# A change to a kernel

A Trainium2 kernel in Tile. Each change is traced through the code before it is run; then its result is given, and at the end why.

## The inputs

From the reference program:

~~~python
D_MODEL = 1024
BATCH = 1
SEQ = 1024
DEPTH = 2
N_A_LAYERS = DEPTH // 2
N_B_LAYERS = DEPTH - N_A_LAYERS
M_EXPAND = 2
M_D_INNER = M_EXPAND * D_MODEL
M_HEADDIM = 64
M_HEADS = M_D_INNER // M_HEADDIM
M_GROUPS = 4
M_D_STATE = 128
M_D_CONV = 4
M_CHUNK = 128
M_CONV_DIM = M_D_INNER + 2 * M_GROUPS * M_D_STATE
M_IN_DIM = 2 * M_D_INNER + 2 * M_GROUPS * M_D_STATE + M_HEADS
SB_HEAD_DIM = 64
SB_HEADS = D_MODEL // SB_HEAD_DIM
SB_WIDTH = SB_HEADS * SB_HEAD_DIM
SB_BLOCK = 128
EPS = 1e-6
kernel_name = 'yoco_mamba2_stickbreaking_adaln'
_drawn_inputs = setup_inputs
def setup_inputs(seed: int = 0) -> dict:
    key = jax.random.key(seed)
    ks = jax.random.split(key, 24)
    f32 = jnp.float32
    def nrm(k, shape, fan_in, mult=1.0):
        return jax.random.normal(k, shape, f32) * (mult * fan_in ** -0.5)
    def gain(k, shape):
        return 1.0 + 0.05 * jax.random.normal(k, shape, f32)
    def small(k, shape):
        return 0.01 * jax.random.normal(k, shape, f32)
    x = jax.random.normal(ks[0], (BATCH, SEQ, D_MODEL), f32)
    c = jax.random.normal(ks[1], (BATCH, D_MODEL), f32)
    ada_w = nrm(ks[2], (DEPTH, D_MODEL, 3 * D_MODEL), D_MODEL, 0.5)
    ada_b = small(ks[3], (DEPTH, 3 * D_MODEL))
    norm_g = gain(ks[4], (DEPTH, D_MODEL))
    m_in_w = nrm(ks[5], (N_A_LAYERS, D_MODEL, M_IN_DIM), D_MODEL)
    m_conv_w = nrm(ks[6], (N_A_LAYERS, M_D_CONV, M_CONV_DIM), M_D_CONV)
    m_conv_b = small(ks[7], (N_A_LAYERS, M_CONV_DIM))
    dt0 = jnp.exp(jax.random.uniform(ks[8], (N_A_LAYERS, M_HEADS), f32,
                                     np.log(1e-3).astype(np.float32), np.log(1e-1).astype(np.float32)))
    m_dt_bias = dt0 + jnp.log(-jnp.expm1(-dt0))
    m_a_log = jnp.log(jax.random.uniform(ks[9], (N_A_LAYERS, M_HEADS), f32, 1.0, 16.0))
    m_d = 1.0 + 0.1 * jax.random.normal(ks[10], (N_A_LAYERS, M_HEADS), f32)
    m_norm_g = gain(ks[11], (N_A_LAYERS, M_D_INNER))
    m_out_w = nrm(ks[12], (N_A_LAYERS, M_D_INNER, D_MODEL), M_D_INNER)
    kv_ada_w = nrm(ks[13], (D_MODEL, 2 * D_MODEL), D_MODEL, 0.5)
    kv_ada_b = small(ks[14], (2 * D_MODEL,))
    kv_norm_g = gain(ks[15], (D_MODEL,))
    kv_w = nrm(ks[16], (D_MODEL, 2 * SB_WIDTH), D_MODEL)
    sb_in_w = nrm(ks[17], (N_B_LAYERS, D_MODEL, 2 * SB_WIDTH), D_MODEL)
    sb_out_w = nrm(ks[18], (N_B_LAYERS, SB_WIDTH, D_MODEL), SB_WIDTH)
    final_g = gain(ks[19], (D_MODEL,))
    return {'x': x, 'c': c, 'ada_w': ada_w, 'ada_b': ada_b, 'norm_g': norm_g,
            'm_in_w': m_in_w, 'm_conv_w': m_conv_w, 'm_conv_b': m_conv_b,
            'm_dt_bias': m_dt_bias, 'm_a_log': m_a_log, 'm_d': m_d,
            'm_norm_g': m_norm_g, 'm_out_w': m_out_w,
            'kv_ada_w': kv_ada_w, 'kv_ada_b': kv_ada_b, 'kv_norm_g': kv_norm_g, 'kv_w': kv_w,
            'sb_in_w': sb_in_w, 'sb_out_w': sb_out_w, 'final_g': final_g}
def setup_inputs(seed=0):
    import zlib
    import numpy as np
    out = dict(_drawn_inputs(seed))
    spreads = {}
    factors = {'ada_b': 4.536,
     'm_conv_b': 8.0,
     'm_d': 2.99,
     'm_norm_g': 3.998,
     'kv_ada_b': 8.0,
     'kv_norm_g': 7.829}
    for name, (base, spread) in spreads.items():
        noise = np.random.default_rng([zlib.crc32(name.encode()), seed]).standard_normal(out[name].shape)
        drawn = base * np.exp(spread * noise) if base else spread * noise
        out[name] = __import__('jax').numpy.asarray(drawn.astype(out[name].dtype))
    for name, factor in factors.items():
        out[name] = (out[name] * factor).astype(out[name].dtype)
    return out
~~~

## The kernel

This version passes the check below. Parts that the changes do not touch are left out, as marked.

~~~python
from contextlib import ExitStack
import numpy as np
import concourse.bacc as _bacc
import concourse.bass as bass
import concourse.tile as _tile
from concourse import mybir
from concourse._compat import with_exitstack
from concourse.bass_utils import run_bass_kernel_spmd as _run
from concourse.masks import make_identity
F32 = mybir.dt.float32
F32R = mybir.dt.float32r
AF = mybir.ActivationFunctionType
# ... lines 13 to 15 left out
P = 128
D = 1024
T = 1024
ND = D // P
NH = 2
HT = T // NH
DI = 2048
G = 4
HPG = 8
NC_ = T // P
CPH = HT // P
EPS = 1e-6
# ... lines 28 to 33 stand in the diff
for _n, _w in (("b_sh0", 8), ("b_sc0", 8), ("b_ga0", 8), ("b_kvsh", 8), ("b_kvsc", 8),
               ("b_sh1", 8), ("b_sc1", 8), ("b_ga1", 8), ("g0", 8), ("g1", 8), ("gkv", 8),
               ("gfin", 8), ("gm", 16), ("cw", 96), ("cb", 24), ("dsk", 16), ("dtb", 32),
               ("alog", 32)):
    VEC[_n] = (_o, _w)
    _o += _w
NV = _o
def f(ap):
    return ap.bitcast(F32)
@with_exitstack
def tile_trunk(ctx, tc, xT, c, vec, ada0, adar, wxbc, wwave, wdt, wz, wmo, wk, wv, wq, wqz, wso, out,
               dbg=None):
    nc = tc.nc
    V, S, Q, E, Y = nc.vector, nc.scalar, nc.gpsimd, nc.tensor, nc.sync
    def pool(es, name, bufs=1, **kw):
        return es.enter_context(tc.tile_pool(name=name, bufs=bufs, reuse_waits="tile", **kw))
    const = pool(ctx, "const")
    ident = const.tile([P, P], F32, name="ident")
# ... lines 52 to 60 stand in the diff
    def vv(n, i=None, m=1):
        o, w = VEC[n]
        if i is None:
            return vt[:, o:o + w]
        return vt[:, o + i:o + i + m]
    c_d = tc.dram_tile([8, P], F32, name="c_d")
    xs_d = [tc.dram_tile([6, P, T], F32, name=f"xs_d{g}") for g in range(G)]
    ac_d = tc.dram_tile([NC_ * 32, P], F32, name="ac_d")
# ... lines 69 to 84 stand in the diff
    def weight_pools(es, n, nr, nw):
        wp["r"] = pool(es, f"wraw{n}", bufs=nr)
        wp["h"] = pool(es, f"whp{n}", bufs=nw)
        wp["l"] = pool(es, f"wlp{n}", bufs=nw)
    esw = ctx.enter_context(ExitStack())
    weight_pools(esw, 0, 2, 2)
    esy = esw.enter_context(ExitStack())
    pdt = pool(esy, "pdtv")
    dtv, wdv, acv, eev, nac = [pdt.tile([P, NC_, 32], F32, name=n)
                               for n in ("dtv", "wdv", "acv", "eev", "nac")]
    def xi(m):
        return (m // 4, m % 4) if m < 16 else (m % 4, 4 + (m - 16) // 4)
    def act_tile(name):
# ... lines 98 to 111 stand in the diff
    def mm3(ps, wh, wl, xh, xl, first, last):
        E.matmul(ps, wh, xh, start=first, stop=False)
        E.matmul(ps, wh, xl, start=False, stop=False)
        E.matmul(ps, wl, xh, start=False, stop=last)
    def mm3r(ps, xh, xl, wh, wl, first, last):
        E.matmul(ps, xh, wh, start=first, stop=False)
        E.matmul(ps, xh, wl, start=False, stop=False)
        E.matmul(ps, xl, wh, start=False, stop=last)
    def inv_rms(ps, r, t, n):
        S.activation(r, ps, AF.Ln, bias=epsb, scale=1.0 / n)
        S.activation(r, r, AF.Exp, scale=-0.5)
        refine(ps, r, t, n)
    def refine(ps, r, t, n):
        V.scalar_tensor_tensor(out=t, in0=r, scalar=-0.5 / n, in1=r, op0=ALU.mult, op1=ALU.mult)
        V.scalar_tensor_tensor(out=t, in0=ps, scalar=n * EPS, in1=t, op0=ALU.add, op1=ALU.mult)
        V.scalar_tensor_tensor(out=r, in0=t, scalar=1.5, in1=r, op0=ALU.add, op1=ALU.mult)
    def modulate(tp, x, rb, s, b, hi, lo, name):
        hx = tp.tile([P, HT], F32, tag="hx", name="hx" + name)
# ... lines 130 to 142 stand in the diff
        pada = pool(es0, "pada0", bufs=2)
        ET = mybir.EngineType
        ms = es0.enter_context(ExitStack())
        ms.enter_context(tc.manual_schedule(engines={ET.PE, ET.Activation, ET.Pool, ET.DVE}))
        xt = [[px.tile([P, HT], F32, name=f"x{d}_{hf}") for hf in range(NH)] for d in range(ND)]
        def load_x(hf, ds):
            for d in ds:
                Y.dma_start(out=xt[d][hf], in_=xT[d, :, hf * HT:(hf + 1) * HT])
        load_x(0, range(4))
        Y.dma_start(out=c_d, in_=c8)
        load_x(0, range(4, ND))
        Y.dma_start(out=crow, in_=c_d.rearrange("j p -> (j p)").partition_broadcast(P))
        NW = 3
        a0s, wws = [], []
        for d in range(ND):
            a0 = pada.tile([P, 2, D], F32, tag="a0", name=f"a0_{d}", bufs=4)
            Y.dma_start(out=a0, in_=ada0[d])
            ww = pada.tile([P, NW, P], F32, tag="ww", name=f"ww{d}", bufs=3)
            Y.dma_start(out=ww, in_=wwave[d])
# ... lines 162 to 170 left out
        def squares(hf, *ds):
            for d in ds:
                sq = [tp.tile([P, HT], F32, tag="sq", name=f"sq{d}_{hf}_{i}", bufs=6) for i in range(2)]
# ... lines 174 to 182 left out
        def rms(hf):
            inv_rms(sps[hf], rbs[hf], tp.tile([P, HT], F32, tag="rt", name=f"rt{hf}"), D)
# ... lines 185 to 195 left out
        def load_dt():
            raw = wp["r"].tile([P, 8, 32], F32, tag="r", name="rdt")
            Y.dma_start(out=raw, in_=wdt)
            wd = wp["h"].tile([P, 8, 64], F32R, tag="h", name="hdt")
# ... lines 200 to 209 left out
        def high(d, hf):
            hx = tp.tile([P, HT], F32, tag="hx", name=f"hx0_{d}_{hf}", bufs=3)
            S.activation(hx, xt[d][hf], AF.Identity, bias=mod[:, SH0, d:d + 1],
                         scale=mod[:, SC0, d:d + 1])
# ... lines 214 to 231 left out
        V.scalar_tensor_tensor(out=vv("b_sc0"), in0=vv("b_sc0"), scalar=1.0, in1=vv("g0"), op0=ALU.add,
                               op1=ALU.mult)
# ... lines 234 to 265 left out
        for d in range(2, ND):
# ... lines 267 to 276 left out
            if d == 4:
                wd = load_dt()
# ... lines 279 to 285 left out
        def conv(m, ps):
            ac = pc.tile([P, T], F32, tag="cv", name=f"cv{m}")
# ... lines 288 to 313 left out
        def do_dt():
            sb = px.tile([64, T], F32, tag="sq", name="dtsb")
# ... lines 316 to 352 left out
            pa = mm_tile("pacum")
# ... lines 354 to 366 left out
            for i in range(2):
                E.transpose(pt2[:, i * P:(i + 1) * P],
                            acv.rearrange("p c h -> p (c h)")[:, i * P:(i + 1) * P], ident)
# ... lines 370 to 376 left out
        todo = [m for m in order if m >= NW]
        do_dt()
        for m in range(NW):
            raw = pc.tile([P, T], F32, tag="rw", name=f"rw{m}", bufs=2)
            S.copy(raw, wave[m])
            conv(m, raw)
        for n, m in enumerate(todo):
            wh, wl = wnext if n == 0 else load_w(wxbc[m], f"x{m}")
            ps = pp.tile([P, T], F32, tag="pr", name=f"pr{m}")
            for k in range(ND):
                for hf in range(NH):
                    mm3(ps[:, hf * HT:(hf + 1) * HT], wh[:, k, :], wl[:, k, :], *h0[k][hf],
                        k == 0, k == ND - 1)
            conv(m, ps)
            if n >= 3 and n % 3 == 0 and n // 3 <= 6:
                ada_rest(n // 3 - 1)
    if dbg and "xs" in dbg:
        for m in range(24):
            Y.dma_start(out=dbg["xs"][m], in_=xs_d[xi(m)[0]][xi(m)[1]])
        Y.dma_start(out=dbg["dt"], in_=dtv)
        Y.dma_start(out=dbg["ac"], in_=acv)
        Y.dma_start(out=dbg["wd"], in_=wdv)
# ... lines 399 to 411 stand in the diff
            wh, wl = load_w(wz[4 * g + j], f"z{g}_{hf}_{j}")
            ps = mm_tile(f"pz{g}_{hf}_{j}")
            for k in range(ND):
                mm3(ps, wh[:, k, :], wl[:, k, :], *h0[k][hf], k == 0, k == ND - 1)
                if k == ND - 1:
                    S.copy(dst, ps)
                yield
        def load_g(g, hf):
            n = f"{g}_{hf}"
# ... lines 421 to 432 stand in the diff
            g, xg, bt, ct = u["g"], u["xg"], u["bt"], u["ct"]
            n = f"{g}_{c}"
            h0_ = HPG * g
            hsl = slice(h0_, h0_ + HPG)
            cs = slice((c % CPH) * P, (c % CPH + 1) * P)
            sh3 = [P, HPG, P]
            r0 = c * 32 + h0_
# ... lines 440 to 446 stand in the diff
            Q.affine_select(out=lm, in_=lm, pattern=[[0, HPG], [1, P]], compare_op=ALU.is_ge,
                            fill=-1e30, base=0, channel_multiplier=-1)
            for h in range(HPG):
                S.activation(lm[:, h, :], lm[:, h, :], AF.Exp, bias=nac[:, c, h0_ + h:h0_ + h + 1])
            px = ppt.tile([P, 512], F32, tag="px", name="px" + n)
            for j in range(4):
                E.transpose(px[:, j * P:(j + 1) * P], xg[:, j, cs], ident)
            pb = ppt.tile([P, 2 * P], F32, tag="pb", name="pb" + n)
            E.transpose(pb[:, 0:P], bt[:, cs], ident)
            E.matmul(pb[:, P:], bt[:, cs], ct[:, cs], start=True, stop=True)
            px3 = px.rearrange("p (h k) -> p h k", k=64)
# ... lines 458 to 485 stand in the diff
                    S.copy(st[g], ps)
                else:
                    s3 = st[g].rearrange("p (h k) -> p h k", k=64)
                    Q.tensor_tensor(out=s3, in0=s3, op=ALU.mult,
                                    in1=eev[:, c, hsl].unsqueeze(2).to_broadcast([P, HPG, 64]))
                    V.tensor_tensor(out=st[g], in0=ps, in1=st[g], op=ALU.add)
            yd = ppt.tile([P, 4, P], F32, tag="yd", name="yd" + n)
            for h in range(HPG):
                E.matmul(yd[64 * (h % 2):64 * (h % 2) + 64, h // 2, :], xd[:, h, :], lm[:, h, :],
                         start=True, stop=True)
            if c == 0:
                V.tensor_copy(ysl, yd)
            else:
                V.tensor_tensor(out=ysl, in0=yd, in1=eb, op=ALU.add)
        def gate(u, last):
            g, hf, xg, sz, y = u["g"], u["hf"], u["xg"], u["sz"], u["y"]
            n = f"{g}_{hf}"
# ... lines 503 to 509 stand in the diff
                eng.tensor_tensor(out=y[:, j, :], in0=y[:, j, :], in1=sz[:, j, :], op=ALU.mult)
# ... lines 511 to 528 stand in the diff
                Y.dma_start(out=ys_d[g][hf][j], in_=y[:, j, :])
        units = [load_g(0, 0)]
        for j in range(4):
            if j == 2:
                stage = chunk_a(units[0], 0)
# ... lines 534 to 540 stand in the diff
            if cc == 0 and i + 1 < 2 * G:
                units.append(load_g((i + 1) % G, (i + 1) // G))
            z = iter(())
            if i + 1 < 2 * G:
                v = units[i + 1]
                z = zproj(v["g"], v["hf"], cc, v["sz"][:, cc, :])
            for _ in range(3):
                next(z, None)
# ... lines 549 to 566 stand in the diff
                Y.dma_start(out=dbg["ys"][k, :, hf * HT:(hf + 1) * HT], in_=ys_d[k // 4][hf][k % 4])
# ... lines 568 to 576 stand in the diff
        def load_y(hf):
            hs = slice(hf * HT, (hf + 1) * HT)
            yy = []
            for k in range(16):
                mk = b_tile if hf == 1 and k < 8 else act_tile
                yy.append((mk(f"yh{k}_{hf}"), mk(f"yl{k}_{hf}")))
            for k in range(16):
                hi, lo = yy[k]
                r = pyr.tile([P, HT], F32, tag="yr", name=f"yr{k}_{hf}")
                Y.dma_start(out=r, in_=ys_d[k // 4][hf][k % 4])
                S.copy(hi, r)
                V.tensor_tensor(out=lo, in0=r, in1=f(hi), op=ALU.subtract)
            return yy
        x1 = [[None] * NH for _ in range(ND)]
        hk = [[None] * NH for _ in range(ND)]
        h1 = [[None] * NH for _ in range(ND)]
        rb = [None] * NH
        ynext = load_y(0)
        for hf in range(NH):
            hs = slice(hf * HT, (hf + 1) * HT)
            yy = ynext
            sqs = pxa.tile([P, HT], F32, tag="sqs", name=f"sqs1_{hf}")
            for d in range(ND):
# ... lines 600 to 603 left out
                for kh in range(2):
                    wh, wl = load_w(wmo[kh, d], f"o{d}_{hf}_{kh}")
                    for k in range(8):
                        mm3(ps, wh[:, k, :], wl[:, k, :], *yy[kh * 8 + k], kh + k == 0, kh * 8 + k == 15)
                V.scalar_tensor_tensor(out=x1[d][hf], in0=ps, scalar=mod[:, GA0, d:d + 1], in1=xr,
                                       op0=ALU.mult, op1=ALU.add)
                Y.dma_start(out=x1_d[d][hf], in_=x1[d][hf])
                if d == 0:
                    S.activation(sqs, x1[d][hf], AF.Square)
                else:
                    sq = tp.tile([P, HT], F32, tag="hx", name=f"sq1_{d}_{hf}")
                    S.activation(sq, x1[d][hf], AF.Square)
                    Q.tensor_tensor(out=sqs, in0=sqs, in1=sq, op=ALU.add)
            if hf == 0:
                ynext = load_y(1)
            ps = pp.tile([P, HT], F32, tag="ss", name=f"ss1_{hf}")
            E.matmul(ps, ones, sqs, start=True, stop=True)
            rb[hf] = px1.tile([P, HT], F32, name=f"rb1_{hf}")
            inv_rms(ps, rb[hf], tp.tile([P, HT], F32, tag="hx", name=f"rt1_{hf}"), D)
            mk = act_tile if hf == 0 else b_tile
            for d in range(ND):
                hk[d][hf] = (mk(f"hkh{d}_{hf}"), mk(f"hkl{d}_{hf}"))
                modulate(tp, x1[d][hf], rb[hf], mod[:, KSC, d:d + 1], mod[:, KSH, d:d + 1], *hk[d][hf],
                         f"k_{d}_{hf}")
        if dbg and "x1" in dbg:
            for k in range(8):
                for hf in range(2):
                    Y.dma_start(out=dbg["x1"][k, :, hf * HT:(hf + 1) * HT], in_=x1_d[k][hf])
        if dbg and dbg.get("stop") == 3:
            return
        for hf in range(NH):
            hs = slice(hf * HT, (hf + 1) * HT)
            for m in range(8):
                wh, wl = load_w(wk[m], f"k{m}_{hf}")
                ps = mm_tile(f"pk{m}_{hf}")
                for k in range(ND):
                    mm3(ps, wh[:, k, :], wl[:, k, :], *hk[k][hf], k == 0, k == ND - 1)
                kh = tp.tile([P, HT], F32R, tag="kh", name=f"kh{m}_{hf}")
# ... lines 642 to 650 stand in the diff
                for kp in range(4):
                    wh, wl = load_w(wv[ch, kp], f"v{kp}_{ch}_{hf}", (2, 512))
                    for kk in range(2):
                        k = kp * 2 + kk
                        for s in range(4):
                            ss = slice(s * P, (s + 1) * P)
                            mm3r(ps[s], hk[k][hf][0][:, ss], hk[k][hf][1][:, ss], wh[:, kk, :],
                                 wl[:, kk, :], k == 0, k == ND - 1)
# ... lines 659 to 666 stand in the diff
                                in_=f(vt_))
            if hf == 0:
                for h2 in range(NH):
                    for d in range(ND):
                        h1[d][h2] = (act_tile(f"h1h{d}_{h2}"), act_tile(f"h1l{d}_{h2}"))
                        modulate(tp, x1[d][h2], rb[h2], mod[:, SC1, d:d + 1], mod[:, SH1, d:d + 1],
# ... lines 673 to 686 stand in the diff
        hi, lo = act_tile(f"gh{k}_{hf}"), act_tile(f"gl{k}_{hf}")
        S.copy(hi, g)
        V.tensor_tensor(out=lo, in0=g, in1=f(hi), op=ALU.subtract)
        gg[hf][k] = hi, lo
    def load_gs(hf, k):
        r = pg.tile([P, HT], F32, tag="gr", name=f"gr{k}_{hf}")
        Y.dma_start(out=r, in_=gs_d[k][hf])
        split_g(hf, k, r)
    with ExitStack() as es:
        pa = pool(es, "p5", bufs=2)
# ... lines 697 to 722 stand in the diff
                for k in range(ND):
                    mm3(ps, wh[:, k, :], wl[:, k, :], *h1[k][hf], k == 0, k == ND - 1)
                    if k == ND - 1:
                        S.activation(sz, ps, AF.Sigmoid)
                        V.tensor_tensor(out=sz, in0=ps, in1=sz, op=ALU.mult)
                    yield
        def oproj(d):
            if d < NPRE:
                t = pg.tile([P, HT], F32, tag="x2", name=f"x2_{d}", bufs=NPRE)
                Y.dma_start(out=t, in_=x1_d[d][1])
                x2p.append(t)
            wh, wl = load_w(wso[d], f"so{d}", parts=4)
            ps = mm_tile(f"pso{d}")
            for k in range(7):
                mm3(ps, wh[:, k, :], wl[:, k, :], *gg[1][k], k == 0, k == 6 and d < NPRE)
                if k == 6 and d < NPRE:
                    V.scalar_tensor_tensor(out=t, in0=ps, scalar=mod[:, GA1, d:d + 1], in1=t,
                                           op0=ALU.mult, op1=ALU.add)
# ... lines 741 to 772 stand in the diff
                                fill=fill, base=0, channel_multiplier=1)
            Q.memset(kp[:, w:w + 1], 1.0)
            V.tensor_tensor_scan(out=kp[:, 0:w][:, ::-1], data0=kp[:, 0:w][:, ::-1],
                                 data1=kp[:, 0:w][:, ::-1], initial=1.0, op0=ALU.mult, op1=ALU.bypass)
            Q.tensor_tensor(out=be[:, 0:w], in0=be[:, 0:w], in1=kp[:, 1:w + 1], op=ALU.mult)
            return be
        def transposes(p, a, i, be, ah, al):
            n = f"{p}_{a}_{i}"
            tc_ = slice((i % 2) * P, (i % 2 + 1) * P)
            for b0 in range(0, i + 1, 4):
                m = min(4, i + 1 - b0)
                ps = pp.tile([P, 4, P], F32, tag="at", name=f"at{n}_{b0}", bufs=3)
                for j in range(m):
                    E.transpose(ps[:, j, :], be[:, (b0 + j) * P:(b0 + j + 1) * P], ident)
                hi, lo = ah[b0 // 4][:, 0:m, tc_], al[b0 // 4][:, 0:m, tc_]
                S.copy(hi, ps[:, 0:m, :])
                V.tensor_tensor(out=lo, in0=ps[:, 0:m, :], in1=f(hi), op=ALU.subtract)
        def av(p, a, t, ah, al):
            n = f"{p}_{a}_{t}"
            vv_, g = heads[p, a][1], gs[p]
            ps = pp.tile([P, 256], F32, tag="av", name="av" + n, bufs=1)
            nj = 2 * t + 2
            for j in range(nj):
                cs = slice(P, 256) if j == nj - 1 else slice(0, 256)
                for x in (ah, al):
                    E.matmul(ps[:, cs], vv_[:, j, :], x[j // 4][:, j % 4, cs],
                             start=j == 0 and x is ah, stop=j == nj - 1 and x is al)
            mr = slice(64 * a, 64 * a + 64)
            orr = slice(64 - 64 * a, 128 - 64 * a)
            tmp = pa.tile([P, 256], F32, tag="ot", name="ot" + n)
            S.copy(tmp[mr], ps[orr])
            V.tensor_tensor(out=g[mr, t * 256:(t + 1) * 256], in0=ps[mr], in1=tmp[mr], op=ALU.add)
            if a == 1 and t in (1, 2):
                hf = t // 2
                hs = slice(hf * HT, (hf + 1) * HT)
                V.tensor_tensor(out=g[:, hs], in0=g[:, hs], in1=szs[p][hf], op=ALU.mult)
                if p < 7:
                    Y.dma_start(out=gs_d[p][hf], in_=g[:, hs])
# ... lines 811 to 821 stand in the diff
                    yield from qproj(p + 1)
                yield from zproj1(p)
            for k in range(7):
                load_gs(1, k)
            for d in range(NPRE + 1):
                yield from oproj(d)
        fl = filler()
# ... lines 829 to 838 stand in the diff
                p, a, i = steps[m]
                t = i // 2
                if i % 2 == 0:
                    rows[p, a, t] = [[pa.tile([P, 4, 256], F32R, tag=tg, name=f"{tg}{p}_{a}_{t}_{b}", bufs=3)
# ... lines 843 to 846 left out
            for _ in range((rate + 1) // 2):
                next(fl, None)
            for r in now:
                av(*r[1])
            if n < len(steps):
                p, a, i = steps[n]
                if n % 8 == 0:
                    if a == 0:
                        gs[p] = pa.tile([P, T], F32, tag="g", name=f"g{p}", bufs=1)
# ... lines 856 to 863 stand in the diff
        for _ in fl:
            pass
        if dbg and "gs" in dbg:
            for k in range(8):
                for hf in range(2):
                    Y.dma_start(out=dbg["gs"][k, :, hf * HT:(hf + 1) * HT], in_=gs_d[k][hf])
        if dbg and dbg.get("stop") == 5:
            return
    with ExitStack() as es:
        pw = pool(es, "p6w")
        pf = pool(es, "p6", bufs=2)
# ... lines 875 to 881 stand in the diff
            S.copy(h, r)
            V.tensor_tensor(out=l, in0=r, in1=f(h), op=ALU.subtract)
            wos[d] = h, l
        def finish(hf, c0, c1, ds, x2, r):
            for d, t in zip(ds, x2):
                V.scalar_tensor_tensor(out=t, in0=t, scalar=vv("gfin", d), in1=r, op0=ALU.mult,
                                       op1=ALU.mult)
                Y.dma_start(out=out[d, :, hf * HT + c0:hf * HT + c1], in_=t)
                yield
        keep_w(NPRE + 1)
        keep_w(7)
        w7 = load_w(wso[:, :, 7, :].rearrange("d p c -> p d c"), "s7")
        done = iter(())
        for hf, c0, c1, ds in ((1, 0, 512, (0, 5, 1, 2, 3, 4, 6, 7)), (0, 0, 256, (6, 7, 0, 1, 2, 3, 4, 5)),
                               (0, 256, 512, (6, 7, 0, 1, 2, 3, 4, 5))):
            w = c1 - c0
            last = hf == 0 and c0 > 0
            n = f"{hf}_{c0}"
            sh = [P, w]
            sqs = pf.tile(sh, F32, tag="sqs", name="sqs2_" + n)
# ... lines 902 to 905 left out
            for i, d in enumerate(ds):
# ... lines 907 to 919 left out
                    ps = pp.tile([P, HT], F32, tag="pq", name=f"ps{d}_{n}", bufs=4)[:, 0:w]
# ... lines 921 to 936 left out
                else:
                    sq = pf.tile(sh, F32, tag="sq", name=f"sq2_{d}_{n}")
# ... lines 939 to 950 left out
            r = pf.tile(sh, F32, tag="rb", name="rb2_" + n)
            inv_rms(pss, r, pf.tile(sh, F32, tag="sq", name="rt2_" + n), D)
            done = finish(hf, c0, c1, ds, x2, r)
        for eng, i0, i1 in ((Q, 0, 2), (V, 2, 5), (V, 5, 8)):
# ... lines 955 to 962 left out
def layout(x, c, ada_w, ada_b, norm_g, m_in_w, m_conv_w, m_conv_b, m_dt_bias, m_a_log, m_d,
# ... lines 964 to 973 left out
    vec = np.zeros((P, NV), np.float32)
# ... lines 975 to 995 left out
    a["wz"] = _col_tiles(w_in[:, :DI])
    a["wmo"] = con(_col_tiles(m_out_w[0]).reshape(8, P, 2, 8, P).transpose(2, 0, 1, 3, 4))
    a["wk"] = _col_tiles(kv_w[:, :D])
    a["wv"] = con(kv_w[:, D:].reshape(4, 2, P, 2, 512).transpose(3, 0, 2, 1, 4))
    a["wq"] = _col_tiles(sb_in_w[0][:, :D])
    a["wqz"] = _col_tiles(sb_in_w[0][:, D:])
    a["wso"] = _col_tiles(sb_out_w[0])
# ... lines 1003 to 1016 left out
~~~

## The check

Each version is built for the chip and then run in the instruction-level simulator with its race detector on. The run must end, and the outputs must be finite and agree with the reference within bounds. A version can fail by a data race, a semaphore race, a deadlock, NaN or inf, wrong values, a read of memory that it has not written, or a refusal by the build. The simulator fills memory that was never written with NaN and refuses most reads of bytes that still belong to an earlier tile. Tile gives a tile its slot at its first write; tiles of one tag take their slots in the order in which the code first writes them, while other ready work may be reordered; a deadlock over slots is found when the kernel is built. The race detector takes semaphore waits and drains, with what follows from them, as order. Queue order serves between TensorE's matmuls and transposes, except in the row-tile case below; on another engine it does not order a compute instruction's write after an earlier compute instruction's read, whatever the distance. It also counts as data races, when nothing orders them, two engines on one PSUM bank and 32-partition quadrant, reads included; two matmuls from different row tiles of one tiling mode into one bank and quadrant; and two Pool instructions in which different Q7 cores both read or both write the same 16 partitions, the cores being counted from each operand's start partition. A wait on an engine's compute instruction covers its earlier compute instructions. Most reads of SBUF or PSUM bytes last written under another tensor's name are refused, padding included.

## Change 1, to the kernel above

~~~diff
--- before.py
+++ after.py
@@ -28,6 +28,7 @@
 LAG = 3
 AVD = 1
 NPRE = 5
+GST = 1
 ADAP = 4
 VEC = {}
 _o = 0
@@ -52,9 +53,6 @@
     make_identity(nc, ident)
     ones = const.tile([P, P], F32, name="ones")
     Q.memset(ones, 1.0)
-    tri = const.tile([P, P], F32, name="tri")
-    Q.affine_select(out=tri, in_=ones, pattern=[[1, P]], compare_op=ALU.is_ge, fill=0.0, base=0,
-                    channel_multiplier=-1)
     epsb = const.tile([P, 1], F32, name="epsb")
     Q.memset(epsb, EPS)
     vt = const.tile([P, NV], F32, name="vt")
@@ -69,16 +67,12 @@
     ea_d = tc.dram_tile([NC_ * 32, P], F32, name="ea_d")
     ys_d = [[tc.dram_tile([4, P, HT], F32, name=f"ys_d{g}_{hf}") for hf in range(NH)] for g in range(G)]
     x1_d = [[tc.dram_tile([P, HT], F32, name=f"x1_d{d}_{hf}") for hf in range(NH)] for d in range(ND)]
-    kd_d = [[tc.dram_tile([P, T], F32, name=f"kd_d{p}_{a}") for a in range(2)] for p in range(8)]
+    kh_d = [tc.dram_tile([P, T], F32, name=f"kh_d{p}") for p in range(8)]
     kl_d = [tc.dram_tile([P, T], F32, name=f"kl_d{p}") for p in range(8)]
     vs_d = [tc.dram_tile([4, P, 8, 256], F32, name=f"vs_d{c}") for c in range(2)]
     gs_d = [[tc.dram_tile([P, HT], F32, name=f"gs_d{p}_{hf}") for hf in range(NH)] for p in range(8)]
     mod = const.tile([P, 8, 8], F32, name="mod")
     SH0, SC0, GA0, KSH, KSC, SH1, SC1, GA1 = range(8)
-    c8 = const.tile([8, P], F32, name="c8")
-    Y.dma_start(out=c8, in_=c)
-    S.activation(c8, c8, AF.Silu)
-    tc.keep_in_program_order(S.preload_act_table_set("natural_log_exp_and_others"))
     act = pool(ctx, "act", bufs=32)
     pmm = pool(ctx, "pmm", bufs=2, space=PSUM)
     wp = {}
@@ -98,14 +92,16 @@
         return act.tile([P, HT], F32R, tag="a", name=name)
     def mm_tile(name):
         return pmm.tile([P, HT], F32, tag="mm", name=name)
-    def load_w(src, name, shape=(8, P), parts=1):
+    def load_w(src, name, shape=(8, P), parts=1, pin=False):
         r = wp["r"].tile([P, *shape], F32, tag="r", name="r" + name)
         Y.dma_start(out=r, in_=src)
         h = wp["h"].tile([P, *shape], F32R, tag="h", name="h" + name)
         l = wp["l"].tile([P, *shape], F32R, tag="l", name="l" + name)
         n = shape[0] // parts
         for i in range(0, shape[0], n):
-            S.copy(h[:, i:i + n, :], r[:, i:i + n, :])
+            cp = S.copy(h[:, i:i + n, :], r[:, i:i + n, :])
+            if pin:
+                tc.keep_in_program_order(cp)
             V.tensor_tensor(out=l[:, i:i + n, :], in0=r[:, i:i + n, :], in1=f(h[:, i:i + n, :]),
                             op=ALU.subtract)
         return h, l
@@ -130,13 +126,18 @@
         V.scalar_tensor_tensor(out=hx, in0=x, scalar=s, in1=rb, op0=ALU.mult, op1=ALU.mult)
         S.activation(hi, hx, AF.Identity, bias=b)
         V.scalar_tensor_tensor(out=lo, in0=hx, scalar=b, in1=f(hi), op0=ALU.add, op1=ALU.subtract)
-    def store_dbg(name, ap_out, tile_):
-        if dbg and name in dbg:
-            Y.dma_start(out=ap_out(dbg[name]), in_=tile_)
     h0 = [[None] * NH for _ in range(ND)]
     with ExitStack() as es:
         pp = pool(es, "pp1", bufs=3, space=PSUM)
-        crow = pool(es, "pcr").tile([P, D], F32, name="crow")
+        pcr = pool(es, "pcr")
+        crow = pcr.tile([P, D], F32, name="crow")
+        c8 = pcr.tile([8, P], F32, name="c8")
+        Y.dma_start(out=c8, in_=c)
+        S.activation(c8, c8, AF.Silu)
+        tc.keep_in_program_order(S.preload_act_table_set("natural_log_exp_and_others"))
+        tri = pcr.tile([P, P], F32, name="tri")
+        Q.affine_select(out=tri, in_=ones, pattern=[[1, P]], compare_op=ALU.is_ge, fill=0.0, base=0,
+                        channel_multiplier=-1)
         es0 = es.enter_context(ExitStack())
         px = pool(es0, "px")
         tp = pool(es0, "tp1", bufs=2)
@@ -399,13 +400,14 @@
         Y.dma_start(out=dbg["mod"], in_=mod)
     if dbg and dbg.get("stop") == 1:
         return
-    pyr = pool(esy, "pyr", bufs=4)
+    pyr = pool(esy, "pyr", bufs=3)
     pxa = pool(esy, "pxa")
     with ExitStack() as es:
         ms = es.enter_context(ExitStack())
-        ms.enter_context(tc.manual_schedule(engines={mybir.EngineType.PE}))
+        ms.enter_context(tc.manual_schedule(engines={mybir.EngineType.PE, mybir.EngineType.Pool}))
+        py = pool(es, "p2y", bufs=2)
+        pst = pool(es, "p2s")
         pq = pool(es, "p2q", bufs=2)
-        pst = pool(es, "p2s")
         pw = pool(es, "p2w", bufs=2)
         ppt = pool(es, "p2t", space=PSUM)
         def zproj(g, hf, j, dst):
@@ -421,12 +423,12 @@
             hs = slice(hf * HT, (hf + 1) * HT)
             xg = pw.tile([P, 4, HT], F32, tag="xg", name="xg" + n)
             Y.dma_start(out=xg, in_=xs_d[g][0:4, :, hs].rearrange("j p t -> p j t"))
-            bt = pq.tile([P, HT], F32, tag="bt", name="bt" + n)
+            bt = pq.tile([P, HT], F32, tag="bt", name="bt" + n, bufs=1)
             Y.dma_start(out=bt, in_=xs_d[g][4, :, hs])
             ct = pq.tile([P, HT], F32, tag="ct", name="ct" + n)
             Y.dma_start(out=ct, in_=xs_d[g][5, :, hs])
             sz = pw.tile([P, 4, HT], F32, tag="sz", name="sz" + n)
-            y = pw.tile([P, 4, HT], F32, tag="y", name="y" + n)
+            y = py.tile([P, 4, HT], F32, tag="y", name="y" + n)
             return dict(g=g, hf=hf, xg=xg, bt=bt, ct=ct, sz=sz, y=y)
         st = [pst.tile([P, 512], F32, name=f"st{g}") for g in range(G)]
         def chunk_a(u, c):
@@ -440,7 +442,7 @@
             lm = pq.tile(sh3, F32, tag="lm", name="lm" + n, bufs=3)
             Y.dma_start(out=lm, in_=ac_d[r0:r0 + 8, :].rearrange("h t -> (h t)").partition_broadcast(P)
                         .rearrange("p (h t) -> p h t", t=P))
-            eb = pq.tile([P, 4, P], F32, tag="eb", name="eb" + n)
+            eb = pq.tile([P, 4, P], F32, tag="eb", name="eb" + n, bufs=1)
             ev = ea_d[r0:r0 + 8, :].rearrange("(j a) t -> a j t", a=2)
             for a in range(2):
                 Y.dma_start(out=eb[64 * a:64 * a + 64], in_=ev[a].partition_broadcast(64))
@@ -458,28 +460,42 @@
             xd = pq.tile([P, HPG, 64], F32, tag="xd", name="xd" + n)
             V.tensor_tensor(out=xd, in0=px3, op=ALU.mult,
                             in1=dtv[:, c, hsl].unsqueeze(2).to_broadcast([P, HPG, 64]))
-            xw = bs = None
+            V.tensor_tensor(out=lm, in0=pb[:, P:].unsqueeze(1).to_broadcast(sh3), in1=lm, op=ALU.mult)
+            return xd, px3, pb, lm, eb
+        def chunk_c(u, c, px3, pb):
+            g = u["g"]
+            n = f"{g}_{c}"
+            sp = {}
             if c < NC_ - 1:
-                xw = pq.tile([P, HPG, 64], F32, tag="xw", name="xw" + n)
+                xw = py.tile([P, HPG, 64], F32, tag="xw", name="xw" + n, bufs=1)
                 V.tensor_tensor(out=xw, in0=px3, op=ALU.mult,
-                                in1=wdv[:, c, hsl].unsqueeze(2).to_broadcast([P, HPG, 64]))
-                bs = pq.tile([P, P], F32, tag="bs", name="bs" + n)
-                S.copy(bs, pb[:, 0:P])
-            V.tensor_tensor(out=lm, in0=pb[:, P:].unsqueeze(1).to_broadcast(sh3), in1=lm, op=ALU.mult)
-            return xd, xw, bs, lm, eb
-        def chunk_b(u, c, xd, xw, bs, lm, eb):
-            g, ct = u["g"], u["ct"]
+                                in1=wdv[:, c, HPG * g:HPG * g + HPG].unsqueeze(2)
+                                .to_broadcast([P, HPG, 64]))
+                xw = xw.rearrange("p h k -> p (h k)")
+                xh = py.tile([P, 512], F32R, tag="xwh", name="xwh" + n, bufs=1)
+                xl = py.tile([P, 512], F32R, tag="xwl", name="xwl" + n, bufs=1)
+                S.copy(xh, xw)
+                Q.tensor_tensor(out=xl, in0=xw, in1=f(xh), op=ALU.subtract)
+                sp["xw"] = xh, xl
+                bh, bl = [py.tile([P, P], F32R, tag=m, name=m + n, bufs=1) for m in ("bsh", "bsl")]
+                S.copy(bh, pb[:, 0:P])
+                V.tensor_tensor(out=bl, in0=pb[:, 0:P], in1=f(bh), op=ALU.subtract)
+                sp["bs"] = bh, bl
+            return sp
+        def chunk_b(u, c, sp, xd, px3, pb, lm, eb):
+            g = u["g"]
             n = f"{g}_{c}"
             hsl = slice(HPG * g, HPG * g + HPG)
             cs = slice((c % CPH) * P, (c % CPH + 1) * P)
             ysl = u["y"][:, :, cs]
             if c < NC_ - 1:
                 ps = ppt.tile([P, 512], F32, tag="ps", name="ps" + n)
-                E.matmul(ps, bs, xw.rearrange("p h k -> p (h k)"), start=True, stop=True)
+                mm3(ps, *sp["bs"], *sp["xw"], True, True)
             if c > 0:
                 yo = ppt.tile([P, 4, P], F32, tag="yo", name="yo" + n)
                 for j in range(4):
-                    E.matmul(yo[:, j, :], st[g][:, j * P:(j + 1) * P], ct[:, cs], start=True, stop=True)
+                    E.matmul(yo[:, j, :], st[g][:, j * P:(j + 1) * P], u["ct"][:, cs], start=True,
+                             stop=True)
                 V.tensor_tensor(out=eb, in0=yo, in1=eb, op=ALU.mult)
             if c < NC_ - 1:
                 if c == 0:
@@ -503,7 +519,7 @@
             S.activation(sz, sz, AF.Silu)
             tc.keep_in_program_order(S.preload_act_table_set("natural_log_exp_and_others"))
             eng = V if last else Q
-            sq = pw.tile([P, HT], F32, tag="sq", name=f"sq{n}", bufs=1)
+            sq = u["sq"] = py.tile([P, HT], F32, tag="sq", name=f"sq{n}", bufs=1)
             for j in range(4):
                 V.scalar_tensor_tensor(out=y[:, j, :], in0=xg[:, j, :], scalar=vv("dsk", 4 * g + j),
                                        in1=y[:, j, :], op0=ALU.mult, op1=ALU.add)
@@ -511,18 +527,20 @@
                 if j == 0:
                     S.activation(sq, y[:, 0, :], AF.Square)
                 else:
-                    sj = pw.tile([P, HT], F32, tag="sq2", name=f"sq{n}_{j}")
+                    sj = py.tile([P, HT], F32, tag="sq2", name=f"sq{n}_{j}")
                     S.activation(sj, y[:, j, :], AF.Square)
-                    Q.tensor_tensor(out=sq, in0=sq, in1=sj, op=ALU.add)
-            return sq
-        def norm_store(u, sq):
+                    (Q).tensor_tensor(out=sq, in0=sq, in1=sj, op=ALU.add)
+                if j % GST == GST - 1:
+                    yield
+        def norm_store(u):
+            sq = u["sq"]
             g, hf, y = u["g"], u["hf"], u["y"]
             n = f"{g}_{hf}"
             hs = slice(hf * HT, (hf + 1) * HT)
             ps = ppt.tile([P, HT], F32, tag="rs", name="rs" + n)
             E.matmul(ps, ones, sq, start=True, stop=True)
-            r = pw.tile([P, HT], F32, tag="rb", name="rb" + n, bufs=1)
-            inv_rms(ps, r, pw.tile([P, HT], F32, tag="sq2", name="rt" + n), 512)
+            r = py.tile([P, HT], F32, tag="rb", name="rb" + n, bufs=1)
+            inv_rms(ps, r, py.tile([P, HT], F32, tag="sq2", name="rt" + n), 512)
             for j in range(4):
                 V.scalar_tensor_tensor(out=y[:, j, :], in0=y[:, j, :], scalar=vv("gm", 4 * g + j), in1=r,
                                        op0=ALU.mult, op1=ALU.mult)
@@ -534,7 +552,8 @@
             for _ in zproj(0, 0, j, units[0]["sz"][:, j, :]):
                 pass
         todo = [(i, cc) for i in range(2 * G) for cc in range(CPH)]
-        sq = None
+        gt = iter(())
+        sp = chunk_c(units[0], 0, *stage[1:3])
         for n, (i, cc) in enumerate(todo):
             u = units[i]
             c = u["hf"] * CPH + cc
@@ -549,18 +568,24 @@
             cur = stage
             if n + 1 < len(todo):
                 i2, c2 = todo[n + 1]
-                stage = chunk_a(units[i2], units[i2]["hf"] * CPH + c2)
+                nxt = units[i2], units[i2]["hf"] * CPH + c2
+                stage = chunk_a(*nxt)
             for _ in range(3):
                 next(z, None)
             if cc == 2 and i > 0:
-                norm_store(units[i - 1], sq)
-            chunk_b(u, c, *cur)
+                norm_store(units[i - 1])
+            chunk_b(u, c, sp, *cur)
+            if n + 1 < len(todo):
+                sp = chunk_c(*nxt, *stage[1:3])
             for _ in z:
                 pass
             if cc == CPH - 1:
-                sq = gate(u, n == len(todo) - 1)
+                gt = gate(u, n == len(todo) - 1)
+            next(gt, None)
         ms.close()
-        norm_store(units[-1], sq)
+        for _ in gt:
+            pass
+        norm_store(units[-1])
     if dbg and "ys" in dbg:
         for k in range(16):
             for hf in range(2):
@@ -568,9 +593,9 @@
     if dbg and dbg.get("stop") == 2:
         return
     with ExitStack() as es:
+        bact = pool(es, "bact", bufs=16)
         px1 = pool(es, "px1")
         tp = pool(es, "tp3", bufs=2)
-        bact = pool(es, "bact", bufs=16)
         pp = pool(es, "pp3", space=PSUM)
         def b_tile(name):
             return bact.tile([P, HT], F32R, tag="b", name=name)
@@ -642,9 +667,7 @@
                 kl = tp.tile([P, HT], F32R, tag="kl", name=f"kl{m}_{hf}")
                 S.copy(kh, ps)
                 V.tensor_tensor(out=kl, in0=ps, in1=f(kh), op=ALU.subtract)
-                for a in range(2):
-                    for b in range(2):
-                        Y.dma_start(out=kd_d[m][a][64 * b:64 * b + 64, hs], in_=f(kh[64 * a:64 * a + 64]))
+                Y.dma_start(out=kh_d[m][:, hs], in_=f(kh))
                 Y.dma_start(out=kl_d[m][:, hs], in_=f(kl))
             for ch in range(2):
                 ps = [pp.tile([P, 512], F32, tag=f"v{s}", name=f"pv{s}_{ch}_{hf}") for s in range(4)]
@@ -659,8 +682,9 @@
                 for s in range(4):
                     vt_ = tp.tile([P, 4, 256], F32R, tag="vs", name=f"vs{s}_{ch}_{hf}")
                     pv = ps[s].rearrange("p (q a k) -> p q a k", a=2, k=64)
+                    for a, oh in enumerate((0, 192)):
+                        S.copy(vt_[:, :, oh:oh + 64], pv[:, :, a, :])
                     for a, (oh, ol) in enumerate(((0, 64), (192, 128))):
-                        S.copy(vt_[:, :, oh:oh + 64], pv[:, :, a, :])
                         V.tensor_tensor(out=vt_[:, :, ol:ol + 64], in0=pv[:, :, a, :],
                                         in1=f(vt_[:, :, oh:oh + 64]), op=ALU.subtract)
                     Y.dma_start(out=vs_d[ch][:, :, hf * 4 + s, :].rearrange("q p k -> p q k"),
@@ -673,14 +697,13 @@
                                  *h1[d][h2], f"1_{d}_{h2}")
         if dbg and "kd" in dbg:
             for k in range(8):
-                for hf in range(2):
-                    Y.dma_start(out=dbg["kd"][k, hf], in_=kd_d[k][hf])
+                Y.dma_start(out=dbg["kd"][k, 0], in_=kh_d[k])
                 Y.dma_start(out=dbg["kl"][k], in_=kl_d[k])
                 Y.dma_start(out=dbg["vs"][k], in_=vs_d[k // 4][k % 4])
         if dbg and dbg.get("stop") == 4:
             return
     esw.close()
-    weight_pools(ctx, 1, 1, 2)
+    weight_pools(ctx, 1, 2, 2)
     pg = pool(ctx, "pg", bufs=2)
     gg, x2p, part = [{}, {}], [], {}
     def split_g(hf, k, g):
@@ -697,26 +720,23 @@
         pp = pool(es, "pp5", bufs=2, space=PSUM)
         def qproj(p):
             wh, wl = load_w(wq[p], f"q{p}", parts=4)
-            qa = pa.tile([P, T], F32R, tag="qa", name=f"qa{p}")
-            qb = pa.tile([P, T], F32R, tag="qb", name=f"qb{p}")
-            qs[p] = (qa, qb)
-            for hf in range(NH):
+            qs[p] = [pa.tile([P, T], F32R, tag=f"q{a}", name=f"q{a}_{p}") for a in range(2)]
+            for hf in (1, 0):
                 hs = slice(hf * HT, (hf + 1) * HT)
                 ps = mm_tile(f"pq{p}_{hf}")
                 for k in range(ND):
                     mm3(ps, wh[:, k, :], wl[:, k, :], *h1[k][hf], k == 0, k == ND - 1)
                     if k == ND - 1:
-                        S.copy(qa[0:64, hs], ps[0:64])
-                        S.copy(qb[64:128, hs], ps[64:128])
-                        V.tensor_tensor(out=qa[64:128, hs], in0=ps[0:64], in1=f(qa[0:64, hs]),
-                                        op=ALU.subtract)
-                        V.tensor_tensor(out=qb[0:64, hs], in0=ps[64:128], in1=f(qb[64:128, hs]),
-                                        op=ALU.subtract)
+                        for a in range(2):
+                            S.copy(qs[p][a][0:64, hs], ps[64 * a:64 * a + 64])
+                        for a in range(2):
+                            V.tensor_tensor(out=qs[p][a][64:128, hs], in0=ps[64 * a:64 * a + 64],
+                                            in1=f(qs[p][a][0:64, hs]), op=ALU.subtract)
                     yield
         def zproj1(p):
             wh, wl = load_w(wqz[p], f"qz{p}", parts=4)
             szs[p] = [None] * NH
-            for hf in range(NH):
+            for hf in (1, 0):
                 sz = pa.tile([P, HT], F32, tag="sz", name=f"qsz{p}_{hf}")
                 szs[p][hf] = sz
                 ps = mm_tile(f"pqz{p}_{hf}")
@@ -741,32 +761,32 @@
                 yield
             part[d] = ps, wh, wl
         def load_head(p, a):
-            kd = pa.tile([P, T], F32R, tag="kd", name=f"kd{p}_{a}")
-            Y.dma_start(out=f(kd), in_=kd_d[p][a])
+            kd = pa.tile([P, 2, T], F32R, tag="kd", name=f"kd{p}_{a}")
+            ra = slice(64 * a, 64 * a + 64)
+            for b in range(2):
+                Y.dma_start(out=f(kd[0:64, b, :]), in_=(kl_d if b else kh_d)[p][ra])
+                Y.dma_start(out=f(kd[64:128, b, :]), in_=(kh_d if b else kl_d)[p][ra])
             vv_ = pa.tile([P, 8, P], F32R, tag="vv", name=f"vv{p}_{a}")
             Y.dma_start(out=f(vv_), in_=vs_d[p // 4][p % 4, :, :, a * P:(a + 1) * P])
             return kd, vv_
-        def load_kl(p):
-            kl = pa.tile([P, T], F32R, tag="klt", name=f"klt{p}")
-            Y.dma_start(out=f(kl), in_=kl_d[p])
-            return kl
         def scores(p, a, i):
-            q, kd, kl = qs[p], heads[p, a][0], kls[p]
+            kd, q = heads[p, a][0], qs[p][a]
             n = f"{p}_{a}_{i}"
             w = P * (i + 1)
-            qt = q[a]
-            qh = slice(64 * a, 64 * a + 64)
             ic = slice(i * P, (i + 1) * P)
-            kp = pa.tile([P, T + 1], F32, tag="kp", name="kp" + n, bufs=LAG + 1)
-            be = pa.tile([P, T], F32, tag="be", name="be" + n, bufs=LAG + 1)
-            for c0 in range(0, w, HT):
-                c1 = min(w, c0 + HT)
-                ps = pp.tile([P, HT], F32, tag="sc", name=f"sc{n}_{c0}", bufs=2)
-                o = ps[:, :c1 - c0]
-                E.matmul(o, qt[:, ic], kd[:, c0:c1], start=True, stop=False)
-                E.matmul(o, qt[qh, ic], kl[qh, c0:c1], start=False, stop=True)
-                S.activation(kp[:, c0:c1], o, AF.Sigmoid, scale=-0.125)
-                S.activation(be[:, c0:c1], o, AF.Sigmoid, scale=0.125)
+            big = i >= 4
+            bt, m = ("b", T) if big else ("s", HT)
+            kp = pa.tile([P, m + 1], F32, tag="kp" + bt, name="kp" + n)
+            be = pa.tile([P, m], F32, tag="be" + bt, name="be" + n)
+            cs = (slice(0, w // 2), slice(w // 2, w)) if big else (slice(0, w),)
+            ps = [pp.tile([P, HT], F32, tag="sc", name=f"sc{n}_{c}", bufs=2)[:, 0:x.stop - x.start]
+                  for c, x in enumerate(cs)]
+            for o, x in zip(ps, cs):
+                E.matmul(o, q[:, ic], kd[:, 0, x], start=True, stop=False)
+                E.matmul(o, q[:, ic], kd[:, 1, x], start=False, stop=True)
+            for o, x in zip(ps, cs):
+                S.activation(kp[:, x], o, AF.Sigmoid, scale=-0.125)
+                S.activation(be[:, x], o, AF.Sigmoid, scale=0.125)
             dg = slice(w - P, w)
             for t, fill in ((kp, 1.0), (be, 0.0)):
                 Q.affine_select(out=t[:, dg], in_=t[:, dg], pattern=[[-1, P]], compare_op=ALU.is_gt,
@@ -811,11 +831,10 @@
                 else:
                     split_g(hf, p, g[:, hs])
         es.enter_context(tc.manual_schedule(engines={mybir.EngineType.PE}))
-        qs, szs, heads, kls, gs = {}, {}, {}, {}, {}
+        qs, szs, heads, gs = {}, {}, {}, {}
         for _ in qproj(0):
             pass
         heads[0, 0] = load_head(0, 0)
-        kls[0] = load_kl(0)
         def filler():
             for p in range(8):
                 if p < 7:
@@ -829,10 +848,10 @@
         for _ in range(8):
             next(fl)
         steps = [(p, a, i) for p in range(8) for a in range(2)
-                 for i in ((6, 7, 4, 5, 0, 1, 2, 3) if p == 7 and a == 1 else (6, 7, 0, 1, 4, 5, 2, 3))]
+                 for i in (6, 7, 0, 1, 4, 5, 2, 3)]
         live, rows, ready = {}, {}, []
         for n in range(len(steps) + LAG + AVD):
-            rate = (3, 2, 2, 2, 1, 2, 2, 2)[n % 8]
+            rate = (3, 2, 2, 2, 2, 2, 2, 1)[n % 8]
             m = n - LAG
             now, ready = [r for r in ready if r[0] <= n], [r for r in ready if r[0] > n]
             if 0 <= m < len(steps):
@@ -856,8 +875,6 @@
                     m = n // 8 + 1
                     if m < 16:
                         heads[m // 2, m % 2] = load_head(m // 2, m % 2)
-                        if m % 2 == 0:
-                            kls[m // 2] = load_kl(m // 2)
                 live[n] = scores(p, a, i)
             for _ in range(rate // 2):
                 next(fl, None)
@@ -875,7 +892,7 @@
         pp = pool(es, "pp6", bufs=2, space=PSUM)
         wos = {}
         def keep_w(d):
-            r = pf.tile([P, 8, P], F32, tag="wr", name=f"rs{d}")
+            r = wp["r"].tile([P, 8, P], F32, tag="r", name=f"rs{d}")
             Y.dma_start(out=r, in_=wso[d])
             h = pw.tile([P, 8, P], F32R, name=f"hs{d}")
             l = pw.tile([P, 8, P], F32R, name=f"ls{d}")
~~~

### Trace

1. The diff, in its order.
- `GST = 1` is new.
- `tri` and `c8` move from `const` to `pcr`, and the table preload moves with `c8`.
- `kd_d` becomes `kh_d`; `load_w` gains `pin`, default False.
- `pyr` goes from 4 to 3 buffers. Phase 2's manual schedule now covers PE and Pool. Pool `py` takes `y`, `sq`, `sq2`, `rb`, `xw` and the split operands.
- `bt` and `eb` drop to one buffer.
- `chunk_c` is split from `chunk_a`; the state matmul becomes a three-term F32R `mm3`.
- `gate` becomes a generator; the main loop steps it.
- `bact` moves earlier. K is stored once, and the V copies are regrouped.
- Phase 5: weight `r` has 2 buffers, q is laid out alike for both heads, `kd` is [P, 2, T], `kp`/`be` split into big and small tags, and `rate` and step order change.
- `keep_w` uses the shared `r` tag.

2. `c8` and `tri` in `pcr`. `c8` is loaded by DMA, passed through Silu, then sent to `c_d`, all inside `es`. `tri` is written by `affine_select` from `ones`. Its reader stands in left-out lines near `pa = mm_tile("pacum")`, inside the same `with`. Printed lines show no later use.

3. `chunk_c` operands. `xw`, `xwh`, `xwl`, `bsh`, `bsl` have one buffer each. Can `chunk_c(n+1)` overwrite what `chunk_b(n)` needs? The call `sp = chunk_c(*nxt, *stage[1:3])` stands after `chunk_b(u, c, sp, *cur)`, so the slots fall free in program order. The slice `stage[1:3]` of `(xd, px3, pb, lm, eb)` is `px3, pb`, as the signature wants. `Q.tensor_tensor(out=xl, in0=xw, in1=f(xh))` touches only SBUF, so the Trainium skill's PSUM rule, that GpSimd cannot access PSUM, is kept. `bl` reads PSUM on V. The `mm3` call yields bh·xh, bh·xl and bl·xh with start on the first only. Legal and complete.

4. `eb` with one buffer. `chunk_a(n+1)` issues the DMA of `eb(n+1)` before `chunk_b(n)` reads `eb(n)`. Does a PE or Pool instruction before `chunk_b(n)` need `eb(n+1)`? The PE work of `chunk_a` is the transposes and one matmul on `xg`, `bt`, `ct`; Pool's is the `affine_select` on `lm`. None reads `eb`, so the DMA simply waits and no ring forms. `px(n+1)` likewise: `px(n)` was read by `chunk_c(n)` an iteration earlier.

5. Stepping of `gate`. At `cc == CPH - 1` the loop sets `gt = gate(...)`, and every iteration ends with `next(gt, None)`. With `if j % GST == GST - 1: yield` and GST = 1, each step does one j. For unit i-1:
- end of its cc=3: Silu of `sz`, j=0;
- unit i, end of cc=0: j=1;
- end of cc=1: j=2;
- end of cc=2: j=3.
But `if cc == 2 and i > 0: norm_store(units[i - 1])` stands in the middle of the cc=2 iteration, before that last `next`. So norm_store(i-1) is traced before j=3. By program order, its `E.matmul(ps, ones, sq)` sums three squares, and its j=3 pass scales an ungated `y[:, 3, :]`. This alone gives wrong stored values for units 0 to 6.

6. Does the late j=3 also bind slots? Take i=1. `sz` is in `pw`, two buffers: sz(0) and sz(1) hold both. At i=1, cc=0, `z = zproj(v["g"], v["hf"], cc, v["sz"][:, cc, :])` targets sz(2), first written by `S.copy(dst, ps)` at k=7. Its slot is sz(0)'s, which is released after the last access to sz(0): `eng.tensor_tensor(out=y[:, j, :], in0=y[:, j, :], in1=sz[:, j, :])` at j=3, traced at the end of i=1, cc=2.

7. What waits on that copy? `mm_tile` has tag "mm" with `bufs=2`.
- cc=0's zproj takes one slot; its reader is the blocked `S.copy`.
- cc=1's zproj takes the other slot; its copy also goes to sz(2) and is blocked.
- cc=2's zproj must have a slot for its first matmul, and neither tile has been read out.
That first matmul is issued by `for _ in range(3): next(z, None)`, ahead of `norm_store(units[0])`. PE is in `manual_schedule`, so PE keeps program order: the `rs` matmul of norm_store(0) cannot pass it.

8. Does j=3 of unit 0 need norm_store(0)? It starts with `V.scalar_tensor_tensor(out=y[:, j, :], in0=xg[:, j, :], ... in1=y[:, j, :])`, on the `y[:, 3, :]` that norm_store(0) reads and writes through `in1=r`. `r` comes from `inv_rms(ps, r, ...)`, hence from the `rs` matmul. As norm_store is traced first, j=3 must follow it. Ring:
- zproj cc=2 matmul waits for an "mm" slot;
- the slot waits for `S.copy` into sz(2);
- the copy waits for sz(0)'s release;
- the release waits for gate(0) j=3;
- j=3 waits for norm_store(0)'s write of y;
- that write waits for the `rs` matmul, queued on PE behind zproj cc=2.
Could reordering of ScalarE or VectorE break it? Every link is a data dependency, a slot, or PE's fixed order, so freedom on other engines removes none. In the old code the whole gate was traced at cc=3, so sz(0) came free before i=1 began.

9. Phase 5 `kp`/`be`, two buffers per tag, LAG 3. Big and small steps alternate BBSSBBSS. Iteration n transposes step n-3 before `scores(n)`, so at most steps n-2, n-1 and n live, never three of one kind. It closes.

10. K layout. q holds hi on 0:64 and lo on 64:128; `kd[:, 0]` is kh over kl and `kd[:, 1]` is kl over kh. Two matmuls sum all four products; widths are at most 512, one bank. `sz` order (1, 0) agrees with the order t=2 then t=1 of the multiplies. These are sound.

11. Space: phase 2 loses `bt`, `eb`, `xw`, `bs` and `pyr` buffers and gains about 5 KiB, a net drop; phase 5 drops 8 KiB on `kp`/`be` and adds 4 KiB for `r`, with `kd` and `klt` balancing.

12. Weighing. The early norm_store would give wrong values if the kernel ran, but the ring of steps 6 to 8 arises at i=1, cc=2 on every schedule, and slot cycles are found when the kernel is built. The forecast is a deadlock at build; wrong values come second.

Verdict before the run: it deadlocks (chance of passing: 2 in 100).

### Result

The version deadlocked.

~~~text
DeadlockException: Deadlock detected!
Tile xg2_0_2840 (needed by I-2841, InstDMACopy from kernel.py::425) is waiting for a slot of tag 'xg' of pool 'p2w' (bufs=2); all of that tag's slots are held by xg0_0_2296, xg1_0_2469.
Tile bt2_0_2842 (needed by I-2843, InstDMACopy from kernel.py::427) is waiting for a slot of tag 'bt' of pool 'p2q' (bufs=1); all of that tag's slots are held by bt1_0_2471.
Tile ct3_0_3247 (needed by I-3248, InstDMACopy from kernel.py::429) is waiting for a slot of tag 'ct' of pool 'p2q' (bufs=2); all of that tag's slots are held by ct1_0_2473, ct2_0_2844.
Tile sz2_0_2846 (needed by I-2931, InstTensorCopy from kernel.py::419) is waiting for a slot of tag 'sz' of pool 'p2w' (bufs=2); all of that tag's slots are held by sz0_0_2302, sz1_0_2475.
Tile lm2_1_3267 (needed by I-3268, InstDMACopy from kernel.py::443) is waiting for a slot of tag 'lm' of pool 'p2q' (bufs=3); all of that tag's slots are held by lm1_2_2953, lm1_3_3049, lm2_0_3162.
Tile pz2_0_2_3039 (needed by I-3040, InstMatmult from kernel.py::109) is waiting for a slot of tag 'mm' of pool 'pmm' (bufs=2); all of that tag's slots are held by pz2_0_0_2854, pz2_0_1_2943.
Tile eb1_3_3051 (needed by I-3052, InstDMACopy from kernel.py::448) is waiting for a slot of tag 'eb' of pool 'p2q' (bufs=1); all of that tag's slots are held by eb1_2_2955.
Tile hz3_0_0_3253 (needed by I-3255, InstTensorCopy from kernel.py::102) is waiting for a slot of tag 'h' of pool 'whp0' (bufs=2); all of that tag's slots are held by hz2_0_2_3035, hz2_0_3_3148.
Tile rz3_0_2_3436 (needed by I-3437, InstDMACopy from kernel.py::97) is waiting for a slot of tag 'r' of pool 'wraw0' (bufs=2); all of that tag's slots are held by rz3_0_0_3251, rz3_0_1_3340.
If the tiles on a line above must be live at the same time, raise bufs= for their tag or give some of them another tag.
  line 1029, in kernel: with _tile.TileContext(nc, schedule_with_timeline_sim=True) as tc:
~~~

## Trying a fix

Steps 5 to 8 found it: sz2_0 waits behind sz0_0 and sz1_0, and pz2_0_2 behind pz2_0_0 and pz2_0_1, both "mm" slots. Gate(0) must end before norm_store(0) and PE's cc=2 zproj. Moving norm_store alone leaves Pool's chunk_b(cc=2) in a ring; GST = 2 ends gate at cc=0.

~~~diff
--- before.py
+++ after.py
@@ -29,5 +29,5 @@
 AVD = 1
 NPRE = 5
-GST = 1
+GST = 2
 ADAP = 4
 VEC = {}
~~~

Gate does j=0,1 at the end of cc=3 and j=2,3 at the end of the next cc=0. Its Pool work then follows only PE work that precedes cc=1's zproj, so sz, xg and both "mm" slots come free, and norm_store sees four squares. No buffer is added. The remaining risk is a second fault in the untested parts: single-buffered eb and bt, space, or phase 5. Their recount closes, so a pass is more likely. Chance of passing: 77 in 100.

The patched version passed the check.

The patched version passed, so the order of gate, `norm_store` and PE work closes. The patch cures the fault: with `GST = 2` all four squares are summed before `norm_store`, and sz falls free before cc=2's `zproj`. It gives up the finest spread, two j in a step for one, but keeps the generator and every other hunk. Those hunks passed together, none tested alone; the patched version was not run on a chip.

## Why change 1 failed

The rule is that each step of a spread function must precede, in code order, every consumer of what that step makes. Work in a fixed engine order must also not wait, directly or through other slots, for a slot that a step frees, if that step itself waits for work later in the same order. It comes from dependencies taken in code order, slots that fall free only after the last access to their tile, and the fixed order of PE and Pool. The early `norm_store` also stands in the kernel before the change, where the whole gate at `cc == CPH - 1` protected it.

On a chip. The build stops while the instructions are being ordered, so no program exists and nothing reaches a chip.

The trace in hindsight. The forecast was right. Steps 5 to 8 decided it, and they hold: the step count of the gate, then the ring. Step 2 rested on left-out lines for the reader of `tri`. The second fault, wrong values from a norm taken before j=3 in units 0 to 6, was never reached in the failing version; the patched version removes it as well, since j=3 now comes at the end of cc=0. The patched version keeps `eb`, `bt`, the split operands, the K layout and the small and big `kp`/`be` tags as changed, so its pass agrees with the conclusions of steps 3, 4, 9 and 10 and with the space found in step 11, though no run tested them one by one.

To carry over. When a whole function becomes a generator stepped once per loop trip, list the trip of each step and check that it precedes, in code order, every consumer of what it makes. Then, for each slot that a step frees, find the engine-ordered work that waits for it, also through other slots, and check that the step does not wait for anything queued behind that work.
